# A change to a kernel

A Trainium2 kernel in Tile for eight cores. Each change is traced through the code before it is run; then its result is given, and at the end why.

## The reference

~~~python
import math
import jax, jax.numpy as jnp
from jax import lax
import numpy as np
D_MODEL = 1024
BATCH = 1
SEQ = 512
DEPTH = 1
CHUNK = 64
Q_BLOCK = 128
FOX_HEADS = 8
FOX_HEAD_DIM = 64
FOX_WIDTH = FOX_HEADS * FOX_HEAD_DIM
DIFF_HEADS = 4
DIFF_HALF_DIM = 64
DIFF_HEAD_DIM = 2 * DIFF_HALF_DIM
DIFF_WIDTH = DIFF_HEADS * DIFF_HEAD_DIM
MIX_WIDTH = FOX_WIDTH + DIFF_WIDTH
IN_COLS = 3 * FOX_WIDTH + FOX_HEADS + 3 * DIFF_WIDTH
PEER_HEADS = 8
PEER_N_KEYS = 128
PEER_N_EXPERTS = PEER_N_KEYS * PEER_N_KEYS
PEER_HALF_DIM = 128
PEER_QUERY_DIM = 2 * PEER_HALF_DIM
PEER_TOPK = 16
PEER_TOKEN_BLOCK = 128
RMS_EPS = 1e-6
kernel_name = "hybrid_fox_diffattn_peer_block"
def _rmsnorm(x, g):
    xf = x.astype(jnp.float32)
    y = xf * lax.rsqrt(jnp.mean(xf * xf, axis=-1, keepdims=True) + RMS_EPS)
    return (y * g.astype(jnp.float32)).astype(x.dtype)
def _alibi_slopes(n):
    return jnp.asarray([2.0 ** (-8.0 * (i + 1) / n) for i in range(n)], dtype=jnp.float32)
def _sweep(body, n_blocks):
    out = lax.map(body, jnp.arange(n_blocks))
    nb, b, h, qb, dv = out.shape
    return out.transpose(1, 0, 3, 2, 4).reshape(b, nb * qb, h * dv)
def _forgetting_attention(q, k, v, log_f):
    seq = q.shape[2]
    scale = FOX_HEAD_DIM ** -0.5
    c = jnp.cumsum(log_f, axis=-1)
    key_pos = jnp.arange(seq)
    def body(i):
        start = i * Q_BLOCK
        qb = lax.dynamic_slice_in_dim(q, start, Q_BLOCK, axis=2)
        cq = lax.dynamic_slice_in_dim(c, start, Q_BLOCK, axis=2)
        t = start + jnp.arange(Q_BLOCK)
        logits = (jnp.einsum('bhqd,bhkd->bhqk', qb, k).astype(jnp.float32) * scale
                  + (cq[..., :, None] - c[..., None, :]))
        mask = key_pos[None, :] <= t[:, None]
        p = jax.nn.softmax(jnp.where(mask, logits, -jnp.inf), axis=-1)
        return jnp.einsum('bhqk,bhkd->bhqd', p.astype(v.dtype), v)
    return _sweep(body, seq // Q_BLOCK)
def _differential_attention(q1, k1, q2, k2, v, lam, lambda_init, subln_g):
    seq = q1.shape[2]
    scale = DIFF_HALF_DIM ** -0.5
    slopes = _alibi_slopes(DIFF_HEADS)
    key_pos = jnp.arange(seq)
    def body(i):
        start = i * Q_BLOCK
        q1b = lax.dynamic_slice_in_dim(q1, start, Q_BLOCK, axis=2)
        q2b = lax.dynamic_slice_in_dim(q2, start, Q_BLOCK, axis=2)
        t = start + jnp.arange(Q_BLOCK)
        dist = jnp.abs(t[:, None] - key_pos[None, :]).astype(jnp.float32)
        alibi = -slopes[:, None, None] * dist[None]
        mask = (key_pos[None, :] // CHUNK) <= (t[:, None] // CHUNK)
        l1 = jnp.einsum('bhqd,bhkd->bhqk', q1b, k1).astype(jnp.float32) * scale + alibi
        l2 = jnp.einsum('bhqd,bhkd->bhqk', q2b, k2).astype(jnp.float32) * scale + alibi
        a1 = jax.nn.softmax(jnp.where(mask, l1, -jnp.inf), axis=-1)
        a2 = jax.nn.softmax(jnp.where(mask, l2, -jnp.inf), axis=-1)
        attn = a1 - lam * a2
        o = jnp.einsum('bhqk,bhkd->bhqd', attn.astype(v.dtype), v)
        return _rmsnorm(o, subln_g) * (1.0 - lambda_init)
    return _sweep(body, seq // Q_BLOCK)
def _peer(xn, w_q, sub_keys, u_tab, v_tab):
    b, s, d = xn.shape
    blocks = xn.reshape(-1, PEER_TOKEN_BLOCK, d)
    def body(xb):
        q = (xb @ w_q).reshape(PEER_TOKEN_BLOCK, PEER_HEADS, 2, PEER_HALF_DIM)
        sc = jnp.einsum('thpd,hpkd->thpk', q, sub_keys).astype(jnp.float32)
        s1, i1 = lax.top_k(sc[:, :, 0], PEER_TOPK)
        s2, i2 = lax.top_k(sc[:, :, 1], PEER_TOPK)
        cand = (s1[..., :, None] + s2[..., None, :]).reshape(PEER_TOKEN_BLOCK, PEER_HEADS, -1)
        cidx = (i1[..., :, None] * PEER_N_KEYS + i2[..., None, :]).reshape(PEER_TOKEN_BLOCK, PEER_HEADS, -1)
        top_s, pos = lax.top_k(cand, PEER_TOPK)
        eidx = jnp.take_along_axis(cidx, pos, axis=-1)
        g = jax.nn.softmax(top_s, axis=-1).astype(xb.dtype)
        u_sel = jnp.take(u_tab, eidx, axis=0)
        hid = jax.nn.gelu(jnp.einsum('thkd,td->thk', u_sel, xb), approximate=False) * g
        v_sel = jnp.take(v_tab, eidx, axis=0)
        return jnp.einsum('thk,thkd->td', hid, v_sel)
    return lax.map(body, blocks).reshape(b, s, d)
def setup_float32(seed: int = 0) -> dict:
    key = jax.random.key(0)
    ks = jax.random.split(key, 17)
    f32 = jnp.float32
    n = lambda k, shape, sc: jax.random.normal(k, shape, f32) * sc
    return {
        "x": n(ks[0], (BATCH, SEQ, D_MODEL), 1.0),
        "norm1_g": 1.0 + n(ks[1], (DEPTH, D_MODEL), 0.02),
        "w_in": n(ks[2], (DEPTH, D_MODEL, IN_COLS), D_MODEL ** -0.5),
        "b_f": 2.5 + n(ks[3], (DEPTH, FOX_HEADS), 0.5),
        "lambda_q1": n(ks[4], (DEPTH, DIFF_HALF_DIM), 0.1),
        "lambda_k1": n(ks[5], (DEPTH, DIFF_HALF_DIM), 0.1),
        "lambda_q2": n(ks[6], (DEPTH, DIFF_HALF_DIM), 0.1),
        "lambda_k2": n(ks[7], (DEPTH, DIFF_HALF_DIM), 0.1),
        "subln_g": 1.0 + n(ks[8], (DEPTH, DIFF_HEAD_DIM), 0.02),
        "w_out": n(ks[9], (DEPTH, MIX_WIDTH, D_MODEL), MIX_WIDTH ** -0.5),
        "norm2_g": 1.0 + n(ks[10], (DEPTH, D_MODEL), 0.02),
        "peer_w_q": n(ks[11], (DEPTH, D_MODEL, PEER_HEADS * PEER_QUERY_DIM), D_MODEL ** -0.5),
        "peer_sub_keys": n(ks[12], (DEPTH, PEER_HEADS, 2, PEER_N_KEYS, PEER_HALF_DIM), PEER_HALF_DIM ** -0.5),
        "peer_u": n(ks[13], (DEPTH, PEER_N_EXPERTS, D_MODEL), D_MODEL ** -0.5),
        "peer_v": n(ks[14], (DEPTH, PEER_N_EXPERTS, D_MODEL), 0.5),
        "final_g": 1.0 + n(ks[15], (D_MODEL,), 0.02),
    }
def reference_float32(x, norm1_g, w_in, b_f, lambda_q1, lambda_k1, lambda_q2, lambda_k2,
              subln_g, w_out, norm2_g, peer_w_q, peer_sub_keys, peer_u, peer_v, final_g):
    b, s, _ = x.shape
    split_pts = np.cumsum([FOX_WIDTH, FOX_WIDTH, FOX_WIDTH, FOX_HEADS, DIFF_WIDTH, DIFF_WIDTH])
    h = x
    for layer in range(DEPTH):
        xn = _rmsnorm(h, norm1_g[layer])
        proj = xn @ w_in[layer]
        qa, ka, va, fa, qb, kb, vb = jnp.split(proj, split_pts, axis=-1)
        heads_a = lambda t: t.reshape(b, s, FOX_HEADS, FOX_HEAD_DIM).transpose(0, 2, 1, 3)
        log_f = jax.nn.log_sigmoid((fa + b_f[layer]).astype(jnp.float32)).transpose(0, 2, 1)
        out_a = _forgetting_attention(heads_a(qa), heads_a(ka), heads_a(va), log_f)
        heads_b = lambda t: t.reshape(b, s, DIFF_HEADS, DIFF_HEAD_DIM).transpose(0, 2, 1, 3)
        qb_h, kb_h, vb_h = heads_b(qb), heads_b(kb), heads_b(vb)
        lambda_init = 0.8 - 0.6 * math.exp(-0.3 * layer)
        lam = (jnp.exp(jnp.sum(lambda_q1[layer].astype(jnp.float32) * lambda_k1[layer].astype(jnp.float32)))
               - jnp.exp(jnp.sum(lambda_q2[layer].astype(jnp.float32) * lambda_k2[layer].astype(jnp.float32)))
               + lambda_init)
        out_b = _differential_attention(
            qb_h[..., :DIFF_HALF_DIM], kb_h[..., :DIFF_HALF_DIM],
            qb_h[..., DIFF_HALF_DIM:], kb_h[..., DIFF_HALF_DIM:],
            vb_h, lam, lambda_init, subln_g[layer])
        mixed = jnp.concatenate([out_a, out_b], axis=-1)
        h = h + mixed @ w_out[layer]
        hn = _rmsnorm(h, norm2_g[layer])
        h = h + _peer(hn, peer_w_q[layer], peer_sub_keys[layer], peer_u[layer], peer_v[layer])
    return _rmsnorm(h, final_g)
_drawn_inputs = setup_float32
def setup_float32(seed=0):
    import zlib
    import numpy as np
    out = dict(_drawn_inputs(seed))
    spreads = {}
    factors = {}
    for name, (base, spread) in spreads.items():
        noise = np.random.default_rng([zlib.crc32(name.encode()), seed]).standard_normal(out[name].shape)
        drawn = base * np.exp(spread * noise) if base else spread * noise
        out[name] = __import__('jax').numpy.asarray(drawn.astype(out[name].dtype))
    for name, factor in factors.items():
        out[name] = (out[name] * factor).astype(out[name].dtype)
    return out
def setup_inputs():
    return {k: jnp.asarray(v).astype(jnp.bfloat16) for k, v in setup_float32(0).items()}
def reference(**inputs):
    out = reference_float32(**{k: v.astype(jnp.float32) for k, v in inputs.items()})
    return jax.tree.map(lambda v: v.astype(jnp.bfloat16), out)
~~~

## The kernel

This version passes the check below.

~~~python
from concourse import mybir
import concourse.bass as bass
import ml_dtypes
from contextlib import ExitStack
import numpy as np
ALU = mybir.AluOpType
AF = mybir.ActivationFunctionType
BF = mybir.dt.bfloat16
F32 = mybir.dt.float32
U32 = mybir.dt.uint32
F16 = mybir.dt.float16
EPS = 1e-6
BIG = 3e38
NEG = -1e30
ALL = [list(range(8))]
RECTS = ((0, 1, 16), (1, 2, 8), (2, 4, 5), (4, 8, 3), (8, 16, 1))
NCAND = sum((b - a) * n for a, b, n in RECTS)
def input_shard_spec():
    s = ("core_a", "core_b", "hbm")
    return {
        "b_f": (None, s),
        "w_out": (None, None, s),
        "norm2_g": (None, s),
        "peer_w_q": (None, None, s),
        "peer_sub_keys": (None, s, None, None, None),
        "peer_u": (None, s, None),
        "peer_v": (None, s, None),
    }
def _consts():
    bf = ml_dtypes.bfloat16
    t = np.arange(128)
    tri = np.where(t[None, :] >= t[:, None], -8.0, 0.0).astype(np.float32)
    neg = np.where(np.arange(128)[None, :] > np.arange(128)[:, None], NEG, 0.0).astype(bf)
    u = np.arange(128) % 16
    s = np.arange(128) // 16
    sel = np.zeros((128, 8, 128), np.float32)
    for k in range(8):
        for p in range(128):
            sel[p, k, 16 * k + p % 16] = 1.0
    exp8 = (s[None, :] == np.arange(8)[:, None]).astype(bf)
    dbias = np.zeros((8, 128, 768), np.float32)
    for r in range(8):
        head, par = r // 2, r % 2
        slope = 2.0 ** (-2 * (head + 1))
        for tile, off, n in ((par, 0, 256), (3 - par, 256, 512)):
            q = tile * 128 + np.arange(128)[:, None]
            k = np.arange(n)[None, :]
            b = -8.0 * slope * np.abs(q - k)
            dbias[r, :, off:off + n] = np.where(k // 64 <= q // 64, b, NEG)
    m2 = (u[:, None] == u[None, :]).astype(np.float32) / 1024.0
    cb = np.zeros((128, 384), bf)
    cb[:, 0:128] = np.eye(128)
    cb[:, 128:256] = neg
    cb[0:8, 256:384] = exp8
    return dict(cb=cb, tri=tri, m2=m2, sel=sel.astype(bf), dbias=dbias)
def kernel(tc, ins, outs):
    with tc.manual_schedule():
        _kernel(tc, ins, outs)
def _kernel(tc, ins, outs):
    nc = tc.nc
    V, S, T, P = nc.vector, nc.scalar, nc.tensor, nc.gpsimd
    dram = {k: nc.inline_tensor(v, name="c_" + k) for k, v in _consts().items()}
    X = mybir.AxisListType.X
    stack = ExitStack()
    block = {}
    def open_exchanges(dsts):
        stack.close()
        block["cc"] = stack.enter_context(tc.collective(replica_groups=ALL, shared_outs=dsts, sems=len(dsts)))
        block["n"] = 0
    def exchange(dst, src, pat, rearrange=False, **kw):
        cc = block["cc"]
        sem = cc.sems[block["n"]]
        block["n"] += 1
        kw["rearrange" if rearrange else "repeat"] = pat
        inc = cc.remote_dma_broadcast_einops(dst, src, remote_sem=sem, **kw)
        cc.wait_inc(sem, inc, acquire=[dst])
    AG = "R p f -> S p R f"
    with tc.sbuf_pool(name="sb", bufs=1) as sb, tc.psum_pool(name="ps", bufs=1) as ps:
        cnt = [0]
        def bank(tag="a", bufs=4, shape=(128, 512), dt=F32):
            cnt[0] += 1
            return ps.tile(list(shape), dt, name=f"ps{cnt[0]}", tag=tag, bufs=bufs)
        def f2(name, shape=(128, 512), dt=F32):
            cnt[0] += 1
            return sb.tile(list(shape), dt, name=f"{name}_{cnt[0]}", tag="f2", bufs=8)
        def big(name, shape=(128, 8, 512)):
            return sb.tile(list(shape), BF, name=name, tag="t8", bufs=4)
        def small(name, n, dt=F32, bufs=4):
            cnt[0] += 1
            return sb.tile([128, n], dt, name=f"{name}_{cnt[0]}", tag=name, bufs=bufs)
        xT = big("xT")
        cb = sb.tile([128, 384], BF, name="cb")
        S.dma_start(cb[:], dram["cb"][:, :])
        S.dma_start(xT[:], ins["x"][0], transpose=True)
        S.preload_act_table_set("natural_log_exp_and_others")
        rows = sb.tile([8, 128], BF, name="rows")
        P.dma_start(rows[:], ins["norm1_g"][0].rearrange("(k p) -> k p", p=128))
        pid = nc.sync.partition_id()
        warm = sb.tile([128, 512], BF, name="warm")
        V.memset(warm[:], 0.0)
        ones = sb.tile([128, 128], BF, name="ones")
        V.memset(ones[:], 1.0)
        mean1024 = sb.tile([128, 128], BF, name="mean1024")
        V.memset(mean1024[:], 1.0 / 1024)
        mean128 = sb.tile([128, 128], BF, name="mean128")
        V.memset(mean128[:], 1.0 / 128)
        warm_bank = ["g", 2]
        def keep_warm(n):
            junk = bank(*warm_bank)
            for _ in range(n):
                T.matmul(junk[:], lhsT=ones[:], rhs=warm[:], start=True, stop=True)
        pt_ = T.partition_id()
        sp0 = (pt_ % 2) * 128
        sp1 = 384 - (pt_ % 2) * 128
        keep_warm(4)
        ident, neg, exp8 = cb[:, 0:128], cb[:, 128:256], cb[0:8, 256:384]
        bfc = sb.tile([128, 1], BF, name="bfc")
        P.dma_start(bfc[:], ins["b_f"][0:1, :].to_broadcast([128, 1]))
        lamr = sb.tile([128, 4, 64], BF, name="lamr")
        for i, k in enumerate(("lambda_q1", "lambda_k1", "lambda_q2", "lambda_k2")):
            P.dma_start(lamr[:, i, :], ins[k][0:1, :].to_broadcast([128, 64]))
        rows2 = sb.tile([2, 128], BF, name="rows2")
        P.dma_start(rows2[0:1, :], ins["norm2_g"][0:1, :])
        P.dma_start(rows2[1:2, :], ins["subln_g"][0:1, :])
        fg8 = sb.tile([8, 128], BF, name="fg8")
        P.dma_start(fg8[:], ins["final_g"].rearrange("(k p) -> k p", p=128))
        W = sb.tile([128, 8, 577], BF, name="W", tag="w9", bufs=2)
        w = ins["w_in"][0]
        tri = sb.tile([128, 128], F32, name="tri")
        dmask = sb.tile([128, 768], F32, name="dmask", tag="eq", bufs=1)
        def load_w(*parts):
            for o, src, n in parts:
                nc.sync.dma_start(W[:, :, o:o + n], w[:, bass.ds(src, n)].rearrange("(k p) c -> p k c", p=128))
        load_w((576, pid + 1536, 1), (0, pid * 64, 64), (64, pid * 64 + 512, 64), (256, (pid // 2) * 128 + 2056, 128))
        nc.sync.dma_start(tri[:], dram["tri"][:, :])
        load_w((128, (pid // 2) * 128 + 1544, 128), (384, pid * 64 + 1024, 64), (448, (pid // 2) * 128 + 2568, 128))
        nc.sync.dma_start(dmask[:], dram["dbias"][bass.ds(pid, 1)].rearrange("a p f -> (a p) f"))
        skT = sb.tile([128, 256], BF, name="skT")
        nc.sync.dma_start(skT[:], ins["peer_sub_keys"][0, 0].rearrange("a k c -> (a k) c"), transpose=True)
        UT = [sb.tile([128, 8, 512], BF, name=f"UT{r}", tag="uv", bufs=5) for r in range(4)]
        def load_u(r, a=0, b=512):
            nc.sync.dma_start(UT[r][:, :, a:b], ins["peer_u"][0][r * 512 + a:r * 512 + b, :], transpose=True)
        load_u(0)
        load_u(1, 0, 256)
        wof = sb.tile([128, 8, 128], BF, name="wof")
        for t in range(2):
            nc.sync.dma_start(wof[t * 64:(t + 1) * 64], ins["w_out"][0][0:512, :].rearrange("(h p) c -> p h c", p=64))
        wod = sb.tile([128, 4, 128], BF, name="wod")
        nc.sync.dma_start(wod[:], ins["w_out"][0][512:1024, :].rearrange("(h p) c -> p h c", p=128))
        wq = sb.tile([128, 8, 256], BF, name="wq")
        def load_wq():
            V.memset(wq[:, :, 0:1], 0.0)
            nc.sync.dma_start(wq[:], ins["peer_w_q"][0].rearrange("(k p) c -> p k c", p=128))
        sel = sb.tile([128, 8, 128], BF, name="sel")
        m2 = sb.tile([128, 128], F32, name="m2")
        Vt = [sb.tile([128, 4, 1024], BF, name=f"Vt{r}", tag="uv", bufs=5) for r in range(4)]
        def load_v(r, tiles=range(4)):
            if r < 3:
                V.memset(Vt[r][:, tiles[0], 0:1], 0.0)
            for j in tiles:
                i = r * 4 + j
                nc.sync.dma_start(Vt[r][:, j, :], ins["peer_v"][0][i * 128:(i + 1) * 128, :])
            if r == 1:
                nc.sync.dma_start(sel[:], dram["sel"][:, :, :])
                nc.sync.dma_start(m2[:], dram["m2"][:, :])
        onef = sb.tile([128, 128], F32, name="onef")
        V.memset(onef[:], 1.0)
        vv = sb.tile([128, 4, 256], BF, name="vv")
        V.memset(vv[:, :, 0:64], 1.0)
        epst = sb.tile([128, 1], F32, name="epst")
        V.memset(epst[:], EPS)
        pv = V.partition_id()
        def rstd_of(out, mean_square):
            S.activation(out, mean_square, AF.Ln, bias=epst[0:out.shape[0], :])
            S.activation(out, out, AF.Exp, scale=-0.5)
        pt = bank("s", 2)
        T.matmul(pt[:, 0:8], lhsT=rows[:], rhs=ident[0:8, 0:8], start=True, stop=True)
        keep_warm(13)
        gcol = sb.tile([128, 10], F32, name="gcol")
        V.tensor_copy(gcol[:, 0:8], pt[:, 0:8])
        sq = big("sq")
        rbp = bank("s", 2)
        rb = f2("rb")
        xg = big("xg")
        def gain(k):
            V.tensor_scalar(xg[:, k, :], xT[:, k, :], gcol[:, k:k + 1], None, ALU.mult)
        def square(k, eng):
            if eng is S:
                S.activation(sq[:, k, :], xT[:, k, :], AF.Square)
            else:
                eng.tensor_tensor(sq[:, k, :], xT[:, k, :], xT[:, k, :], ALU.mult)
        for k in range(8):
            gain(k)
        for k in (6, 7):
            square(k, P)
        for k in range(8):
            if k < 4:
                square(k, S)
            elif k < 6:
                square(k, V)
        iotj = sb.tile([128, 128, 16], BF, name="iotj")
        P.iota(iotj[:], [[1, 128], [0, 16]], base=0, channel_multiplier=0, allow_small_or_imprecise_dtypes=True)
        iotc = sb.tile([128, NCAND, 16], BF, name="iotc")
        P.iota(iotc[:], [[1, NCAND], [0, 16]], base=0, channel_multiplier=0, allow_small_or_imprecise_dtypes=True)
        identf = sb.tile([128, 128], F32, name="identf")
        V.tensor_copy(identf[:], ident)
        ident16 = sb.tile([128, 128], F16, name="ident16")
        V.tensor_copy(ident16[:], ident)
        pqk = bank()
        pf = bank("g", 2)
        T.matmul(pf[:, 0:12], lhsT=ones[:], rhs=warm[:, 0:12], start=True, stop=False, skip_group_check=True)
        def forget(ks):
            for k in ks:
                for tt in range(4):
                    T.matmul(pf[:, tt:tt + 1], lhsT=xg[:, k, tt * 128:(tt + 1) * 128], rhs=W[:, k, 576:577], start=False,
                             stop=(k == 7), skip_group_check=True)
        def qk(ks):
            for k in ks:
                T.matmul(pqk[:], lhsT=W[:, k, 0:128], rhs=xg[:, k, :], start=(k == 0), stop=(k == 7))
        def sums(ks):
            for k in ks:
                for tt in range(4):
                    T.matmul(pf[:, 8 + tt:9 + tt], lhsT=sq[:, k, tt * 128:(tt + 1) * 128], rhs=mean1024[:, 0:1], start=False,
                             stop=(k == 5), skip_group_check=True)
        forget((0, 1))
        sums((0,))
        forget((2, 3))
        sums((1,))
        forget((4, 5))
        sums((6, 2))
        forget((6, 7))
        qk(range(1))
        sums((3, 7, 4, 5))
        rc = sb.tile([128, 4], F32, name="rc")
        rstd_of(rc[:], pf[:, 8:12])
        scratch = sb.tile([128, 2304], F32, name="scratch", tag="w9", bufs=2)
        gate, cpr = scratch[:, 0:512], scratch[:, 512:1024]
        zf = sb.tile([128, 4], F32, name="zf")
        V.tensor_tensor(zf[:], pf[:, 0:4], rc[:], ALU.mult)
        V.tensor_scalar(zf[:], zf[:], bfc[:, 0:1], None, ALU.add)
        az = sb.tile([128, 4], F32, name="az")
        V.scalar_tensor_tensor(az[:], zf[:], -1.0, zf[:], ALU.mult, ALU.max)
        S.activation(az[:], az[:], AF.Exp, scale=-1.0)
        S.activation(az[:], az[:], AF.Ln, bias=1.0)
        dgr = scratch[:, 1280:1792].rearrange("p (a f) -> p a f", a=4)
        dgh = dgr.bitcast(BF).rearrange("p a (c f) -> p a c f", c=2)
        for t in range(4):
            V.tensor_scalar(dgh[:, t, 0, :], identf[:], rc[:, t:t + 1], None, ALU.mult)
        for t in range(4):
            V.scalar_tensor_tensor(dgh[:, t, 1, :], identf[:], rc[:, t:t + 1], dgh[:, t, 0, :], ALU.mult, ALU.subtract)
        def project_in(p, o, ks=range(8)):
            for k in ks:
                T.matmul(p[:], lhsT=W[:, k, o:o + 128], rhs=xg[:, k, :], start=(k == 0), stop=(k == 7))
        qk(range(1, 8))
        pdk, pdq = bank(), bank()
        project_in(pdk, 256, range(4))
        for t in range(4):
            for c in range(2):
                T.matmul(rbp[:, t * 128:(t + 1) * 128], lhsT=ones[:], rhs=dgh[:, t, c, :], start=(c == 0), stop=(c == 1))
        S.activation(rb[:], rbp[:], AF.Copy)
        project_in(pdk, 256, range(4, 8))
        qT = sb.tile([64, 512], BF, name="qT")
        kT = sb.tile([64, 512], BF, name="kT")
        sgcol = sb.tile([128, 1], F32, name="sgcol")
        lamt = sb.tile([128, 1], F32, name="lamt")
        lam = lamt[:, 0:1]
        lj = scratch[:, 1024:1152].rearrange("p (a b) -> p a b", a=2)
        l2 = sb.tile([128, 2], F32, name="l2")
        for i in range(2):
            P.tensor_tensor(lj[:, i, :], lamr[:, 2 * i, :], lamr[:, 2 * i + 1, :], ALU.mult)
        V.tensor_reduce(l2[:], lj, X, ALU.add)
        for t, o in enumerate((sp0, sp1)):
            for k in range(8):
                T.matmul(pdq[:, t * 128:(t + 1) * 128], lhsT=W[:, k, 128:256], rhs=xg[:, k, bass.ds(o, 128)], start=(k == 0), stop=(k == 7))
        pt2 = bank("g", 2)
        T.matmul(pt2[:, 0:2], lhsT=rows2[:], rhs=ident[0:2, 0:2], start=True, stop=True)
        lf = sb.tile([128, 8], F32, name="lf")
        V.scalar_tensor_tensor(lf[:, 0:4], zf[:], 0.0, az[:], ALU.min, ALU.subtract)
        V.tensor_scalar(lf[:, 5:6], lf[:, 0:1], -8.0, None, ALU.mult)
        for i in (1, 2):
            V.scalar_tensor_tensor(lf[:, 5 + i:6 + i], lf[:, i:i + 1], -8.0, lf[:, 4 + i:5 + i], ALU.mult, ALU.add)
        for tt in range(4):
            sl = slice(tt * 128, (tt + 1) * 128)
            if tt % 2:
                S.activation(cpr[:, sl], tri[:], AF.Identity, scale=lf[:, tt:tt + 1], bias=lf[:, 4 + tt:5 + tt])
            else:
                V.tensor_scalar(cpr[:, sl], tri[:], lf[:, tt:tt + 1], lf[:, 4 + tt:5 + tt] if tt else 0.0, ALU.mult, ALU.add)
        V.tensor_tensor(qT[:], pqk[0:64, :], rb[0:64, :], ALU.mult)
        V.tensor_tensor(kT[:], pqk[64:128, :], rb[64:128, :], ALU.mult)
        kd = sb.tile([128, 512], BF, name="kd")
        V.tensor_tensor(kd[:], pdk[:], rb[:], ALU.mult)
        qd = sb.tile([128, 2, 128], BF, name="qd")
        sl0 = (pv % 2) * 128
        sl1 = 384 - (pv % 2) * 128
        V.tensor_tensor(qd[:, 0, :], pdq[:, 0:128], rb[:, bass.ds(sl0, 128)], ALU.mult)
        V.tensor_tensor(qd[:, 1, :], pdq[:, 128:256], rb[:, bass.ds(sl1, 128)], ALU.mult)
        V.tensor_copy(gcol[:, 8:10], pt2[:, 0:2])
        V.tensor_scalar(sgcol[:], gcol[:, 9:10], 1.0 - 0.2, None, ALU.mult)
        S.activation(l2[:], l2[:], AF.Exp)
        nb2 = {"a": 4, "s": 2, "g": 2}
        fsp, fes, dsp, dps, dfs, dgs_, tps, pvs = {}, {}, {}, {}, {}, {}, {}, {}
        pT0 = sb.tile([128, 3, 128], BF, name="pT0", tag="Gs", bufs=2)
        pT1 = sb.tile([128, 4, 2, 128], BF, name="pT1", tag="Gs", bufs=2)
        def val(tt, tag):
            pvs[tt] = bank(tag, nb2[tag])
            for k in range(8):
                T.matmul(pvs[tt][:, 0:192], lhsT=xg[:, k, tt * 128:(tt + 1) * 128], rhs=W[:, k, 384:576], start=(k == 0), stop=(k == 7))
        def val_out(tt):
            S.activation(vv[:, tt, 64:256], pvs[tt][:, 0:192], AF.Copy, scale=rc[:, tt:tt + 1])
        def fox_scores(tt, tag):
            n = (tt + 1) * 128
            fsp[tt] = sp = bank(tag, nb2[tag])
            T.matmul(sp[:, 0:n], lhsT=qT[:, tt * 128:n], rhs=kT[:, 0:n], start=True, stop=False, skip_group_check=True)
            T.matmul(sp[:, tt * 128:n], lhsT=ident, rhs=neg, start=False, stop=True, skip_group_check=True)
        def diff_scores(s_, n, tag):
            for c in range(2):
                dsp[s_, c] = bank(tag, nb2[tag])
                T.matmul(dsp[s_, c][:, 0:n], lhsT=qd[c * 64:(c + 1) * 64, s_, :], rhs=kd[c * 64:(c + 1) * 64, 0:n], start=True, stop=True)
        def fox_max(tt):
            n = (tt + 1) * 128
            e = f2(f"ef{tt}")
            st = small("st", 4, bufs=8)
            V.tensor_tensor_reduce(out=e[:, 0:n], in0=fsp[tt][:, 0:n], in1=gate[:, 0:n], scale=-0.125, scalar=BIG, op0=ALU.add, op1=ALU.min,
                                   accum_out=st[:, 0:1])
            fes[tt] = e, st
        def fox_exp(tt):
            n = (tt + 1) * 128
            e, st = fes[tt]
            fes[tt] = pb = small("pb", 512, BF, 4)
            S.activation(pb[:, 0:n], e[:, 0:n], AF.Exp, scale=-1.0, bias=st[:, 0:1])
        def diff_max(s_, c, n, off):
            e = f2(f"ed{s_}{c}")
            st = small("st", 4, bufs=8)
            V.tensor_tensor_reduce(out=e[:, 0:n], in0=dsp[s_, c][:, 0:n], in1=dmask[:, off:off + n], scale=-0.125, scalar=BIG,
                                   op0=ALU.add, op1=ALU.min, accum_out=st[:, 0:1])
            dfs[s_, c] = e, st
        def diff_exp(s_, c, n):
            e, st = dfs[s_, c]
            dps[s_, c] = p = f2(f"pd{s_}{c}", (128, 512), F16)
            S.activation(p[:, 0:n], e[:, 0:n], AF.Exp, scale=-1.0, bias=st[:, 0:1], accum_out=st[:, 1:2])
        def diff_scale(s_):
            for c in range(2):
                st = dfs[s_, c][1]
                V.reciprocal(st[:, 2:3], st[:, 1:2])
                dgs_[s_, c] = d = small("dg16", 128, F16, 4)
                if c:
                    V.tensor_tensor(st[:, 2:3], st[:, 2:3], lam, ALU.mult)
                V.tensor_scalar(d[:], ident16[:], st[:, 2:3], None, ALU.mult)
        def fox_transpose(tt, tp, o):
            for kb in range(tt + 1):
                T.transpose(tp[:, o + kb, :], fes[tt][:, kb * 128:(kb + 1) * 128], ident)
        exs = [sb.tile([128, 256], BF, name=f"exs{h}") for h in range(2)]
        exg = [sb.tile([128, 8, 256], BF, name=f"exg{h}", tag="Gr", bufs=4) for h in range(2)]
        ops, pds, ods, rsds, osqs = {}, {}, {}, {}, {}
        def fox_av(h, tag):
            ops[h] = op = bank(tag, nb2[tag])
            if h == 0:
                T.matmul(op[:, 0:256], lhsT=vv[:, 0, 0:128], rhs=pT0[:, 0:2, :], start=True, stop=False, skip_group_check=True)
                T.matmul(op[:, 128:256], lhsT=vv[:, 1, 0:128], rhs=pT0[:, 2, :], start=False, stop=True, skip_group_check=True)
            else:
                for kb in range(4):
                    lo = 0 if kb < 3 else 1
                    T.matmul(op[:, lo * 128:256], lhsT=vv[:, kb, 0:128], rhs=pT1[:, kb, lo:2, :], start=(kb == 0), stop=(kb == 3),
                             skip_group_check=True)
        def fox_inv(h):
            op = ops[h]
            oz = sb.tile([128, 256], F32, name=f"oz{h}", tag="oz", bufs=1)
            S.activation(oz[64:128, 0:256], op[0:64, 0:256], AF.Ln)
            S.activation(oz[64:128, 0:256], oz[64:128, 0:256], AF.Exp, scale=-1.0)
            ops[h] = op, oz
        def fox_norm(h):
            op, oz = ops[h]
            for t in range(2):
                sl = slice(t * 128, (t + 1) * 128)
                V.tensor_tensor(exs[h][t * 64:(t + 1) * 64, 0:128], op[64:128, sl], oz[64:128, sl], ALU.mult)
        def diff_transpose(s_, n, tag):
            tps[s_] = tp = bank(tag, nb2[tag], (128, 4, 128))
            for kb in range(n // 128):
                for c in range(2):
                    T.matmul(tp[:, kb, :], lhsT=dps[s_, c][:, kb * 128:(kb + 1) * 128], rhs=dgs_[s_, c][:], start=(c == 0), stop=(c == 1))
        def diff_out(s_, n):
            nb = n // 128
            pds[s_] = pd = sb.tile([128, 4, 128], BF, name=f"pd{s_}", tag="pd", bufs=2)
            V.tensor_copy(pd[:, 0:nb, :], tps[s_][:, 0:nb, :])
        def diff_av(s_, n, tag):
            nb = n // 128
            ods[s_] = od = bank(tag, nb2[tag])
            for kb in range(nb):
                T.matmul(od[:, 0:128], lhsT=vv[:, kb, 128:256], rhs=pds[s_][:, kb, :], start=(kb == 0), stop=(kb == nb - 1))
        def diff_square(s_, tag):
            osq = sb.tile([128, 128], BF, name=f"osq{s_}")
            S.activation(osq[:], ods[s_][:, 0:128], AF.Square)
            osqs[s_] = ssp = bank(tag, nb2[tag])
            T.matmul(ssp[:, 0:128], lhsT=mean128[:], rhs=osq[:], start=True, stop=True)
        def diff_rstd(s_):
            rsds[s_] = rsd = sb.tile([128, 128], F32, name=f"rsd{s_}")
            rstd_of(rsd[:], osqs[s_][:, 0:128])
        def diff_norm(s_):
            V.scalar_tensor_tensor(exs[s_][:, 128:256], ods[s_][:, 0:128], sgcol[:, 0:1], rsds[s_][:], ALU.mult, ALU.mult)
        hs, hts = f2("hs"), f2("hts")
        hgx = [sb.tile([128, 260], BF, name=f"hgx{h}") for h in range(2)]
        hgT = big("hgT", (128, 2, 8, 260))
        hnT = big("hnT")
        rs2 = sb.tile([128, 4], F32, name="rs2")
        rc2 = sb.tile([128, 4], F32, name="rc2")
        qhi = sb.tile([128, 2, 2, 256], BF, name="qhi")
        qlo = sb.tile([128, 2, 2, 256], BF, name="qlo")
        def project(h):
            hl = slice(h * 256, (h + 1) * 256)
            hp = [bank(), bank()]
            for r in range(8):
                for t in range(2):
                    T.matmul(hp[t][:, 0:128], lhsT=wof[t * 64:(t + 1) * 64, r, :], rhs=exg[h][t * 64:(t + 1) * 64, r, 0:128],
                             start=(r == 0), stop=False)
            for t in range(2):
                for r in range(8):
                    if (r % 2 if h == 0 else 1 - r % 2) == t:
                        T.matmul(hp[t][:, 0:128], lhsT=wod[:, r // 2, :], rhs=exg[h][:, r, 128:256], start=False, stop=(r >= 6))
                tl = slice(h * 256 + t * 128, h * 256 + (t + 1) * 128)
                V.tensor_tensor(hs[:, tl], hp[t][:, 0:128], xT[:, bass.ds(pv, 1), tl].rearrange("p a f -> p (a f)"), ALU.add)
            V.tensor_scalar(hgx[h][:, 0:256], hs[:, hl], gcol[:, 8:9], None, ALU.mult)
        def project_out(h):
            hl = slice(h * 256, (h + 1) * 256)
            hsq = sb.tile([128, 256], BF, name=f"hsq{h}")
            S.activation(hsq[:], hs[:, hl], AF.Square)
            sp2 = bank("s" if h == 0 else "g", 2)
            for t in range(2):
                T.matmul(sp2[:, t:t + 1], lhsT=hsq[:, t * 128:(t + 1) * 128], rhs=mean1024[:, 0:1], start=True, stop=True)
            V.tensor_copy(hgx[h][:, 256:258], sp2[:, 0:2])
            V.tensor_tensor(hgx[h][:, 258:260], sp2[:, 0:2], hgx[h][:, 256:258], ALU.subtract)
            exchange(hgT[:, h], hgx[h][:], AG)
        def residual(h):
            hl = slice(h * 256, (h + 1) * 256)
            htp = bank("g", 2)
            for t in range(2):
                T.transpose(htp[:, t * 128:(t + 1) * 128], hs[:, h * 256 + t * 128:h * 256 + (t + 1) * 128], identf[:])
            S.activation(hts[:, hl], htp[:, 0:256], AF.Copy)
        rbps, qps = {}, {}
        rbs = f2("rbs")
        def renorm_a(h):
            cl = slice(2 * h, 2 * h + 2)
            V.tensor_reduce(rs2[:, cl], hgT[:, h, :, 256:260].rearrange("p r (a c) -> p c r a", a=2), mybir.AxisListType.XY, ALU.add)
            rstd_of(rs2[:, cl], rs2[:, cl])
            dgs = f2("dgs", (128, 2, 2, 128), BF)
            for t in range(2):
                r = rs2[:, 2 * h + t:2 * h + t + 1]
                V.tensor_scalar(dgs[:, t, 0, :], identf[:], r, None, ALU.mult)
                V.scalar_tensor_tensor(dgs[:, t, 1, :], identf[:], r, dgs[:, t, 0, :], ALU.mult, ALU.subtract)
            rbps[h] = dgs
        def queries(h):
            qps[h] = qp = bank("a", 4, (128, 2, 256))
            for p in range(2):
                for k in range(8):
                    T.matmul(qp[:, p, :], lhsT=wq[:, k, p * 128:(p + 1) * 128], rhs=hgT[:, h, k, 0:256], start=(k == 0), stop=(k == 7))
        def rows_out(h):
            hl = slice(h * 256, (h + 1) * 256)
            dgs = rbps[h]
            rbp2 = bank("g", 2)
            for t in range(2):
                for c in range(2):
                    T.matmul(rbp2[:, t * 128:(t + 1) * 128], lhsT=ones[:], rhs=dgs[:, t, c, :], start=(c == 0), stop=(c == 1))
            S.activation(rbs[:, hl], rbp2[:, 0:256], AF.Copy)
            hn = sb.tile([128, 256], BF, name=f"hn{h}")
            V.scalar_tensor_tensor(hn[:], hs[:, hl], gcol[:, 8:9], rbp2[:, 0:256], ALU.mult, ALU.mult)
            exchange(hnT[:, :, hl], hn[:], AG)
        def queries_out(h):
            S.activation(qhi[:, h], qps[h][:], AF.Copy)
            V.tensor_tensor(qlo[:, h], qps[h][:], qhi[:, h], ALU.subtract)
        scs = []
        def scores(pair):
            sc = bank("s", 2, (128, 2, 2, 128))
            scs.append(sc)
            for h in range(2):
                sl = slice(h * 128, (h + 1) * 128)
                for p in range(2):
                    T.matmul(sc[:, h, p, :], lhsT=qhi[:, pair, p, sl], rhs=skT[:, p * 128:(p + 1) * 128], start=True, stop=False)
                    T.matmul(sc[:, h, p, :], lhsT=qlo[:, pair, p, sl], rhs=skT[:, p * 128:(p + 1) * 128], start=False, stop=True)
        st_ = [dict() for _ in range(4)]
        def route_a(qq):
            d = st_[qq]
            sc = scs[qq // 2][:, qq % 2]
            m = sb.tile([128, 2, 16], F32, name=f"m{qq}", tag="m", bufs=2)
            ix = sb.tile([128, 2, 16], U32, name=f"ix{qq}", tag="ix", bufs=2)
            tmp = sb.tile([128, 2, 128], F32, name=f"tm{qq}", tag="tm", bufs=2)
            for p in range(2):
                V.max(m[:, p, 0:8], sc[:, p, :])
            for p in range(2):
                V.match_replace(tmp[:, p, :], m[:, p, 0:8], sc[:, p, :], -BIG)
            for p in range(2):
                V.max_index(ix[:, p, 0:8], m[:, p, 0:8], sc[:, p, :])
            yield
            for p in range(2):
                V.max(m[:, p, 8:16], tmp[:, p, :])
            for p in range(2):
                V.max_index(ix[:, p, 8:16], m[:, p, 8:16], tmp[:, p, :])
            ca = small("ca", NCAND, bufs=2)
            ce = small("ce", NCAND, bufs=2)
            cd = sb.tile([128, 2, 16], F32, name=f"cd{qq}", tag="cd", bufs=2)
            def rects(eng, dst, src):
                o = 0
                for a, b, n in RECTS:
                    eng.tensor_tensor(dst[:, o:o + (b - a) * n].rearrange("p (a n) -> p a n", n=n),
                                      src[:, 0, a:b].unsqueeze(2).to_broadcast([128, b - a, n]),
                                      src[:, 1, 0:n].unsqueeze(1).to_broadcast([128, b - a, n]), ALU.add)
                    o += (b - a) * n
            rects(V, ca, m)
            yield
            tv = small("tv", 16, bufs=2)
            ti = small("ti", 16, U32, 2)
            ca2 = small("ca2", NCAND, bufs=2)
            V.max(tv[:, 0:8], ca[:])
            V.match_replace(ca2[:], tv[:, 0:8], ca[:], -BIG)
            V.max_index(ti[:, 0:8], tv[:, 0:8], ca[:])
            V.max(tv[:, 8:16], ca2[:])
            dd = sb.tile([128, 4, 16], F32, name=f"d{qq}", tag="d", bufs=2)
            V.max_index(ti[:, 8:16], tv[:, 8:16], ca2[:])
            yield
            V.tensor_scalar(cd[:, 0, :], ix[:, 0, :], 128.0, None, ALU.mult)
            V.tensor_copy(cd[:, 1, :], ix[:, 1, :])
            rects(P, ce, cd)
            V.tensor_scalar(dd[:, 0, :], tv[:], tv[:, 0:1], None, ALU.subtract)
            S.activation(dd[:, 1, :], dd[:, 0, :], AF.Tanh, scale=rc2[:, qq:qq + 1])
            tf = small("tf", 16, BF, 2)
            V.tensor_copy(tf[:], ti[:])
            eq = sb.tile([128, NCAND, 16], BF, name=f"eq{qq}", tag="eqb", bufs=1)
            V.tensor_tensor(eq[:], iotc[:], tf[:].unsqueeze(1).to_broadcast([128, NCAND, 16]), ALU.is_equal)
            ep = sb.tile([128, NCAND, 16], F32, name=f"ep{qq}", tag="eq", bufs=1)
            P.tensor_tensor(ep[:], eq[:], ce[:].unsqueeze(2).to_broadcast([128, NCAND, 16]), ALU.mult)
            z = small("z", 2, bufs=2)
            pk = sb.tile([128, 3, 16], BF, name=f"pk{qq}", tag="pk", bufs=2)
            V.tensor_scalar(dd[:, 2, :], dd[:, 1, :], -1.0, 1.0, ALU.mult, ALU.add)
            V.reciprocal(dd[:, 2, :], dd[:, 2, :])
            V.scalar_tensor_tensor(dd[:, 3, :], dd[:, 1, :], 1.0, dd[:, 2, :], ALU.add, ALU.mult, accum_out=z[:, 0:1])
            V.reciprocal(z[:, 1:2], z[:, 0:1])
            V.tensor_scalar(pk[:, 2, :], dd[:, 3, :], z[:, 1:2], None, ALU.mult)
            d.update(ep=ep, pk=pk)
        routes = [route_a(q) for q in range(4)]
        def finish_routes(qq):
            for _ in routes[qq]:
                pass
        def route_b(qq):
            ep, pk = st_[qq]["ep"], st_[qq]["pk"]
            code = small("co", 16, U32, 2)
            with nc.allow_low_precision(reason="one nonzero integer below 2**14 per row"):
                V.tensor_reduce(code[:], ep[:].rearrange("p c k -> p k c"), X, ALU.add)
            ij = sb.tile([128, 2, 16], U32, name=f"ij{qq}", tag="ij", bufs=2)
            V.tensor_scalar(ij[:, 0, :], code[:], 7, None, ALU.logical_shift_right)
            V.tensor_scalar(ij[:, 1, :], code[:], 127, None, ALU.bitwise_and)
            V.tensor_copy(pk[:, 0:2, :], ij[:])
        hid = [big("hid0"), big("hid1")]
        def hidden(i):
            hh = bank()
            for k in range(8):
                T.matmul(hh[:], lhsT=UT[i // 4][:, k, (i % 4) * 128:(i % 4 + 1) * 128], rhs=hnT[:, k, :], start=(k == 0), stop=(k == 7))
            S.activation(hid[i // 8][:, i % 8, :], hh[:], AF.Gelu)
        NRAW = 3
        raw = {}
        def hidden_raw(i, h):
            if h == 0:
                raw[i] = bank()
            for k in range(8):
                T.matmul(raw[i][:, h * 256:(h + 1) * 256], lhsT=UT[i // 4][:, k, (i % 4) * 128:(i % 4 + 1) * 128], rhs=hgT[:, h, k, 0:256],
                         start=(k == 0), stop=(k == 7))
        def hidden_out(i):
            t = f2("hr")
            V.tensor_tensor(t[:], raw[i][:], rbs[:], ALU.mult)
            S.activation(hid[i // 8][:, i % 8, :], t[:], AF.Gelu)
        cp = bank("s", 2)
        T.matmul(cp[:], lhsT=onef[:], rhs=cpr, start=True, stop=True)
        S.activation(gate, cp[:], AF.Copy)
        diff_scores(0, 256, "g")
        diff_max(0, 0, 256, 0)
        diff_exp(0, 0, 256)
        diff_max(0, 1, 256, 0)
        diff_exp(0, 1, 256)
        fox_scores(0, "a")
        fox_scores(1, "a")
        fox_max(0)
        fox_exp(0)
        fox_max(1)
        fox_exp(1)
        diff_scores(1, 512, "a")
        val(0, "s")
        val(1, "s")
        V.scalar_tensor_tensor(lam, l2[:, 1:2], -(0.8 - 0.6), l2[:, 0:1], ALU.add, ALU.subtract)
        diff_scale(0)
        diff_max(1, 0, 512, 256)
        val_out(0)
        val_out(1)
        diff_exp(1, 0, 512)
        tp0 = bank("a", 4, (128, 4, 128), BF)
        diff_transpose(0, 256, "a")
        fox_transpose(0, tp0, 0)
        fox_transpose(1, tp0, 1)
        fox_scores(2, "a")
        fox_scores(3, "s")
        V.tensor_copy(pT0[:], tp0[:, 0:3, :])
        diff_out(0, 256)
        diff_av(0, 256, "g")
        fox_av(0, "g")
        diff_max(1, 1, 512, 256)
        fox_max(2)
        diff_square(0, "s")
        fox_inv(0)
        diff_rstd(0)
        val(2, "a")
        val(3, "a")
        keep_warm(1)
        fox_max(3)
        fox_norm(0)
        diff_norm(0)
        diff_exp(1, 1, 512)
        open_exchanges([exg[0][:], exg[1][:], hgT[:, 0], hgT[:, 1], hnT[:, :, 0:256], hnT[:, :, 256:512]])
        exchange(exg[0][:], exs[0][:], AG)
        fox_exp(2)
        diff_scale(1)
        fox_exp(3)
        val_out(2)
        val_out(3)
        diff_transpose(1, 512, "a")
        tp2 = bank("a", 4, (128, 4, 128), BF)
        fox_transpose(2, tp2, 0)
        tp3 = bank("s", 2, (128, 4, 128), BF)
        fox_transpose(3, tp3, 0)
        keep_warm(1)
        diff_out(1, 512)
        S.activation(pT1[:, 0:3, 0, :], tp2[:, 0:3, :], AF.Copy)
        V.tensor_copy(pT1[:, :, 1, :], tp3[:])
        load_wq()
        project(0)
        diff_av(1, 512, "g")
        fox_av(1, "g")
        diff_square(1, "s")
        project_out(0)
        fox_inv(1)
        diff_rstd(1)
        fox_norm(1)
        diff_norm(1)
        exchange(exg[1][:], exs[1][:], AG)
        residual(0)
        keep_warm(2)
        renorm_a(0)
        V.tensor_scalar(rc2[:, 0:2], rs2[:, 0:2], 0.5, None, ALU.mult)
        queries(0)
        project(1)
        queries_out(0)
        hidden_raw(0, 0)
        rows_out(0)
        project_out(1)
        load_v(0, range(2))
        hidden_raw(1, 0)
        residual(1)
        scores(0)
        hidden_raw(2, 0)
        renorm_a(1)
        next(routes[0])
        queries(1)
        rows_out(1)
        V.tensor_scalar(rc2[:, 2:4], rs2[:, 2:4], 0.5, None, ALU.mult)
        queries_out(1)
        next(routes[0])
        hidden_raw(0, 1)
        hidden_raw(1, 1)
        hidden_raw(2, 1)
        scores(1)
        S.preload_act_table_set("gelu_and_others")
        for i in range(NRAW):
            hidden_out(i)
        load_u(1, 256, 512)
        load_u(2)
        load_u(3)
        def send_routes(qq):
            tp = bank("s" if qq == 3 else "g", 2, (128, 4, 128), BF)
            T.transpose(tp[0:48, 0, :], st_[qq]["pk"][:].rearrange("p a b -> p (a b)"), ident)
            pkT = sb.tile([48, 128], BF, name=f"pkT{qq}", tag="pkT", bufs=2)
            S.activation(pkT[:], tp[0:48, 0, :], AF.Copy)
            own = owns[qq]
            exchange(own[:].rearrange("p a b -> p (a b)"), pkT[:], "R (w k) (S u) -> S (R k) (w u)", True, sizes=dict(u=16, k=16))
            st_[qq]["own"] = own
        def onehots(qq):
            own = st_[qq]["own"]
            def bc(i):
                return own[:, i, :].unsqueeze(1).to_broadcast([128, 128, 16])
            AB = sb.tile([128, 2, 128, 16], BF, name=f"AB{qq}", tag="w9", bufs=2)
            A, B = AB[:, 0], AB[:, 1]
            V.tensor_tensor(A, iotj[:], bc(0), ALU.is_equal)
            V.tensor_tensor(B, iotj[:], bc(1), ALU.is_equal)
            V.tensor_tensor(A, A, bc(2), ALU.mult)
            st_[qq]["AB"] = (A, B)
        def gates(qq, cs):
            A, B = st_[qq]["AB"]
            if 0 in cs:
                st_[qq]["Gs"] = sb.tile([128, 128, 16], BF, name=f"Gs{qq}", tag="Gs", bufs=2)
            Gs = st_[qq]["Gs"]
            for c in cs:
                gp = bank(*(("a", 4) if c % 2 else ("g", 2)), (128, 4, 128))
                for u in range(4):
                    T.matmul(gp[:, u, :], lhsT=B[:, :, c * 4 + u], rhs=A[:, :, c * 4 + u], start=True, stop=True)
                S.activation(Gs[:, :, c * 4:(c + 1) * 4], gp[:].rearrange("p u i -> p i u"), AF.Copy)
            if 3 in cs:
                Gr = Grs[qq]
                exchange(Gr[:], Gs[:].rearrange("p (c i) u -> p c (i u)", c=8), "R p S f -> S p R f", True)
                st_[qq]["Gr"] = Gr
        def gate_hidden(qq, z):
            gv = st_[qq]["Gr"][:].rearrange("p R (i u) -> p i R u", u=16)
            hv = hid[z][:, :, qq * 128:(qq + 1) * 128].rearrange("p i (R u) -> p i R u", R=8)
            V.tensor_tensor(hv, hv, gv[:, z * 8:(z + 1) * 8], ALU.mult)
        def outputs(qq, half, between=None):
            sl = slice(qq * 128, (qq + 1) * 128)
            if half == 0:
                st_[qq]["os"] = f2("os", (128, 1024), BF)
                st_[qq]["rv"] = rvs[qq]
            osb, rv = st_[qq]["os"], st_[qq]["rv"]
            lo = half * 512
            for n in ((256, 128, 128) if qq == 3 and half == 1 else (512,)):
                hl = slice(lo, lo + n)
                ov = bank()
                for i in range(16):
                    if between and i == 3:
                        between()
                    T.matmul(ov[:, 0:n], lhsT=hid[i // 8][:, i % 8, sl], rhs=Vt[i // 4][:, i % 4, hl], start=(i == 0), stop=(i == 15))
                S.activation(osb[:, hl], ov[:, 0:n], AF.Copy)
                if qq == 3:
                    exchange(rv[:, hl], osb[:, hl], "R (S u) d -> S (R u) d", True, sizes=dict(u=16))
                lo += n
            if qq < 3 and half == 1:
                exchange(rv[:].rearrange("p (r d) -> p r d", r=8), osb[:], "R (S u) (s d) -> S (s u) R d", True, sizes=dict(u=16, s=8))
        def finish_a(qq):
            rv = st_[qq]["rv"]
            s2 = small("s2", 2, bufs=2)
            jk = small("jk", 128, BF, 2)
            h2 = small("h2", 128, bufs=2)
            if qq < 3:
                V.tensor_reduce(h2[:], rv[:].rearrange("p (r d) -> p d r", r=8), X, ALU.add)
                V.tensor_tensor(h2[:], h2[:], hown[:, qq, :], ALU.add)
                V.tensor_tensor_reduce(out=jk[:], in0=h2[:], in1=h2[:], scale=1.0, scalar=0.0, op0=ALU.mult, op1=ALU.add, accum_out=s2[:, 0:1])
            else:
                pr = bank("s", 2)
                T.matmul(pr[:, 0:128], lhsT=identf[:], rhs=hown[:, qq, :], start=True, stop=False)
                for s in range(8):
                    if s == 4:
                        finish_b(2)
                    T.matmul(pr[:, 0:128], lhsT=sel[:, s, :], rhs=rv[:, s * 128:(s + 1) * 128], start=False, stop=(s == 7))
                S.activation(jk[:], pr[:, 0:128], AF.Square, accum_out=s2[:, 0:1])
                V.tensor_tensor(h2[:], pr[:, 0:128], fgs[:], ALU.mult)
            st_[qq].update(h2=h2, s2=s2)
        def finish_b(qq):
            sl = slice(qq * 128, (qq + 1) * 128)
            h2, s2 = st_[qq]["h2"], st_[qq]["s2"]
            pm = bank("g" if qq == 3 else "s", 2)
            T.matmul(pm[:, 0:1], lhsT=m2[:], rhs=s2[:, 0:1], start=True, stop=True)
            rstd_of(s2[:, 1:2], pm[:, 0:1])
            y = small("y", 128, BF, 2)
            if qq == 3:
                S.activation(y[:], h2[:], AF.Copy, scale=s2[:, 1:2])
            else:
                V.scalar_tensor_tensor(y[:], h2[:], s2[:, 1:2], fgs[:], ALU.mult, ALU.mult)
            yg = ygs[qq]
            exchange(yg[:], y[:], "R (s u) d -> S (R u) (s d)", sizes=dict(u=16))
            nc.sync.dma_start(outs[0][0][sl, :], yg[:])
        fgp = bank("g", 2)
        T.matmul(fgp[:, 0:128], lhsT=exp8, rhs=fg8[:], start=True, stop=True)
        fgs = sb.tile([128, 128], F32, name="fgs")
        S.activation(fgs[:], fgp[:, 0:128], AF.Copy)
        hown = sb.tile([128, 4, 128], F32, name="hown")
        owns = [sb.tile([128, 3, 16], BF, name=f"own{q}") for q in range(4)]
        Grs = [sb.tile([128, 8, 256], BF, name=f"Gr{q}", tag="Gr", bufs=4) for q in range(4)]
        rvs = [sb.tile([128, 1024], BF, name=f"rv{q}") for q in range(4)]
        ygs = [sb.tile([128, 1024], BF, name=f"yg{q}") for q in range(4)]
        flat = "p a b -> p (a b)"
        def hid_range(a, b):
            for i in range(a, b):
                hidden(i)
        finish_routes(0)
        next(routes[1])
        hid_range(NRAW, 5)
        route_b(0)
        hid_range(5, 6)
        finish_routes(1)
        open_exchanges([hown[:].rearrange(flat), owns[0][:].rearrange(flat), owns[1][:].rearrange(flat), Grs[0][:],
                        owns[2][:].rearrange(flat), Grs[1][:], owns[3][:].rearrange(flat), rvs[0][:], Grs[2][:], rvs[1][:], Grs[3][:],
                        ygs[0][:], rvs[2][:], ygs[1][:], rvs[3][:, 0:512], rvs[3][:, 512:768], ygs[2][:], rvs[3][:, 768:896], rvs[3][:, 896:1024],
                        ygs[3][:]])
        exchange(hown[:].rearrange("p a b -> p (a b)"), hts[:], "R (S u) f -> S (R u) f", True, sizes=dict(u=16))
        send_routes(0)
        next(routes[2])
        hid_range(6, 9)
        route_b(1)
        load_v(0, range(2, 4))
        load_v(1)
        send_routes(1)
        onehots(0)
        load_v(2)
        hid_range(9, 11)
        next(routes[2])
        gates(0, (0, 1))
        finish_routes(2)
        hid_range(11, 12)
        load_v(3)
        gates(0, (2, 3))
        route_b(2)
        onehots(1)
        next(routes[3])
        hid_range(12, 14)
        send_routes(2)
        hid_range(14, 15)
        gates(1, (0, 1))
        hid_range(15, 16)
        gates(1, (2, 3))
        gate_hidden(0, 0)
        onehots(2)
        gate_hidden(0, 1)
        next(routes[3])
        outputs(0, 0)
        gates(2, (0, 1))
        for z in range(2):
            gate_hidden(1, z)
        finish_routes(3)
        S.preload_act_table_set("natural_log_exp_and_others")
        route_b(3)
        outputs(0, 1)
        gates(2, (2, 3))
        outputs(1, 0, lambda: send_routes(3))
        onehots(3)
        for z in range(2):
            gate_hidden(2, z)
        finish_a(0)
        outputs(1, 1)
        gates(3, (0, 1))
        gates(3, (2, 3))
        outputs(2, 0, lambda: finish_b(0))
        for z in range(2):
            gate_hidden(3, z)
        outputs(2, 1)
        finish_a(1)
        outputs(3, 0)
        finish_b(1)
        finish_a(2)
        outputs(3, 1)
        finish_a(3)
        finish_b(3)
        stack.close()
~~~

## The check

Each version is built for the chip and then run in the instruction-level simulator with its race detector on. The run must end, and the outputs must be finite and agree with the reference within bounds. A version can fail by a data race, a semaphore race, a deadlock, NaN or inf, wrong values, a read of memory that it has not written, or a refusal by the build. The simulator fills memory that was never written with NaN and refuses most reads of bytes that still belong to an earlier tile. Tile gives a tile its slot at its first write; tiles of one tag take their slots in the order in which the code first writes them, while other ready work may be reordered; a deadlock over slots is found when the kernel is built. The race detector takes semaphore waits and drains, with what follows from them, as order. Queue order serves between TensorE's matmuls and transposes, except in the row-tile case below; on another engine it does not order a compute instruction's write after an earlier compute instruction's read, whatever the distance. It also counts as data races, when nothing orders them, two engines on one PSUM bank and 32-partition quadrant, reads included; two matmuls from different row tiles of one tiling mode into one bank and quadrant; and two Pool instructions in which different Q7 cores both read or both write the same 16 partitions, the cores being counted from each operand's start partition. A wait on an engine's compute instruction covers its earlier compute instructions. Most reads of SBUF or PSUM bytes last written under another tensor's name are refused, padding included.

## Change 1, to the kernel above

~~~diff
--- before.py
+++ after.py
@@ -422,13 +422,13 @@
         def project_out(h):
             hl = slice(h * 256, (h + 1) * 256)
             hsq = sb.tile([128, 256], BF, name=f"hsq{h}")
-            S.activation(hsq[:], hs[:, hl], AF.Square)
             sp2 = bank("s" if h == 0 else "g", 2)
             for t in range(2):
-                T.matmul(sp2[:, t:t + 1], lhsT=hsq[:, t * 128:(t + 1) * 128], rhs=mean1024[:, 0:1], start=True, stop=True)
-            V.tensor_copy(hgx[h][:, 256:258], sp2[:, 0:2])
-            V.tensor_tensor(hgx[h][:, 258:260], sp2[:, 0:2], hgx[h][:, 256:258], ALU.subtract)
-            exchange(hgT[:, h], hgx[h][:], AG)
+                tl = slice(t * 128, (t + 1) * 128)
+                S.activation(hsq[:, tl], hs[:, h * 256 + t * 128:h * 256 + (t + 1) * 128], AF.Square)
+                T.matmul(sp2[:, t:t + 1], lhsT=hsq[:, tl], rhs=mean1024[:, 0:1], start=True, stop=True)
+            V.tensor_copy(hgx[h][:, 256:260].bitcast(F32), sp2[:, 0:2])
+            exchange(hgT[:, h].bitcast(F32), hgx[h][:].bitcast(F32), AG)
         def residual(h):
             hl = slice(h * 256, (h + 1) * 256)
             htp = bank("g", 2)
@@ -439,7 +439,7 @@
         rbs = f2("rbs")
         def renorm_a(h):
             cl = slice(2 * h, 2 * h + 2)
-            V.tensor_reduce(rs2[:, cl], hgT[:, h, :, 256:260].rearrange("p r (a c) -> p c r a", a=2), mybir.AxisListType.XY, ALU.add)
+            V.tensor_reduce(rs2[:, cl], hgT[:, h, :, 256:260].bitcast(F32).rearrange("p r c -> p c r"), X, ALU.add)
             rstd_of(rs2[:, cl], rs2[:, cl])
             dgs = f2("dgs", (128, 2, 2, 128), BF)
             for t in range(2):
@@ -615,6 +615,7 @@
         fox_exp(2)
         diff_scale(1)
         fox_exp(3)
+        load_wq()
         val_out(2)
         val_out(3)
         diff_transpose(1, 512, "a")
@@ -626,12 +627,11 @@
         diff_out(1, 512)
         S.activation(pT1[:, 0:3, 0, :], tp2[:, 0:3, :], AF.Copy)
         V.tensor_copy(pT1[:, :, 1, :], tp3[:])
-        load_wq()
         project(0)
         diff_av(1, 512, "g")
         fox_av(1, "g")
+        project_out(0)
         diff_square(1, "s")
-        project_out(0)
         fox_inv(1)
         diff_rstd(1)
         fox_norm(1)
@@ -643,10 +643,10 @@
         V.tensor_scalar(rc2[:, 0:2], rs2[:, 0:2], 0.5, None, ALU.mult)
         queries(0)
         project(1)
+        hidden_raw(0, 0)
+        project_out(1)
         queries_out(0)
-        hidden_raw(0, 0)
         rows_out(0)
-        project_out(1)
         load_v(0, range(2))
         hidden_raw(1, 0)
         residual(1)
~~~

### Trace

1. Hunks in order.
 - `project_out`: Square of `hs` into `hsq` in two 128-column halves, each followed by its matmul into `sp2`. The bf16 hi/lo pair becomes `V.tensor_copy(hgx[h][:, 256:260].bitcast(F32), sp2[:, 0:2])`, and the exchange uses F32 views.
 - `renorm_a`: reduces an F32 view over X into `rs2`.
 - `load_wq()`: moved before `val_out(2)` (V memset, SP load of `wq`).
 - `project_out(0)`: before `diff_square(1, "s")` (PSUM tag "s").
 - `hidden_raw(0, 0)` and `project_out(1)`: before `queries_out(0)` and `rows_out(0)` (tags "a" and "g", exchange semaphores).

2. Halved Square. For h=1, t=0 it reads `hs` 256:384 and writes `hsq` 0:128; t=1 reads 384:512 and writes 128:256. Each matmul reads exactly the half just written. Both are start=True into columns 0 and 1 of one bank. The second start clears bits but not data, by the Trainium skill on PSUM, and neither column accumulates. Column 0 therefore survives until the V copy.

3. Is the F32 store legal? `hgx` has 260 bf16, 520 bytes. Columns 256:260 begin at byte 512 and form two fp32 words, aligned relative to the padded tile. V reads one PSUM fp32 operand and writes SBUF. Columns 0:256 come from `V.tensor_scalar(hgx[h][:, 0:256], ...)` in `project`, columns 256:260 from the copy, so all 520 bytes are written before the send under the name hgx.

4. Do both exchange sides agree? The source is [128,130] F32. The destination `hgT[:, h]` is [128,8,260] bf16, seen as [128,8,130]. The h=1 base is 8·260·2 = 4160 bytes, a multiple of 4; a row step is 520 bytes. AG maps f=130 to f=130 with R=8. Both sides are F32, so there is no cast, and bf16 pairs travel as bits. A pair would look NaN only if its high half were inf or NaN, and the data is finite.
 `shared_outs` lists `hgT[:, 0]` as bf16 while acquire gets the F32 view. The helper's matching is not printed. `rvs[0]` is already listed flat and exchanged through a rearranged view, so identical shape is not required; for dtype nothing printed decides. This remains a small risk.

5. The reduce. `hgT[:, h, :, 256:260].bitcast(F32)` is [128,8,2]; rearranged it is [128,2,8], and X leaves [128,2], the shape of `rs2[:, cl]`. Formerly elements 256,257 were the high parts for t=0,1 and 258,259 the low parts; now word 0 is t=0 and word 1 is t=1. The sum over eight cores keeps its meaning, with the full fp32 value. `queries` still reads bf16 columns 0:256, the same bytes.

6. `load_wq` earlier. `wq` is untagged with its own slot; its first reader is `queries(0)`. The memset and the load overlap, and Tile adds the wait for that write pair. No exchange call is crossed. V's memset waits for nothing from later code.

7. Tag "s", two slots: ..., `fox_scores(3)`, `diff_square(0)`, `tp3`, then now `sp2(0)`, `ssp(1)`, `scores(0)`. `sp2(0)` can take the slot freed by `diff_rstd(0)`, `ssp(1)` the one freed by the `pT1` copy from `tp3`; both readers are earlier in code. Is there a queue cycle? S Square needs the V adds in `project(0)`, which need T's `project(0)`; T's `sp2` needs S; V's copy needs T. Every arrow points back in code, so none closes.

8. Tag "g": `od`, `op`, `htp(0)`, junk, then `sp2(1)`, `rbp2(0)`, `htp(1)`. `sp2(1)` waits for the S copy in `residual(0)`, `rbp2(0)` needs only junk's matmuls done, and `htp(1)` waits for V's copy of `sp2(1)`. All precede.
 Tag "a", four slots: `qp(0)`, two of `project(1)`, `raw[0]`. All four are live with `qp(0)` unread, and `raw[0]` takes a bank `project(0)` released. `raw[1]` follows `queries_out(0)` in code, and `project(1)`'s banks are read by its V adds, so it does not stall.

9. Semaphores go by call: exg0, hgT0, exg1, hgT1, hnT0, hnT1; formerly hnT0 came before hgT1. Six calls meet six semaphores, the order is the same on every core, and `sem` is taken by count rather than destination. `rows_out(0)` uses `dgs` from `renorm_a(0)`, and `hgx[1]` does not depend on it. The first reader of hgT1, `renorm_a(1)`, still comes after its exchange.

10. Weighing: no order is lost, no slot wait points forward, and shapes and values agree. The riskiest new access is the F32 view in `exchange(hgT[:, h].bitcast(F32), hgx[h][:].bitcast(F32), AG)`. It is closed by the even 260-element row and by `cc.wait_inc(sem, inc, acquire=[dst])` acquiring the same bytes. The forecast is a pass, with a builder refusal of the view as the remaining doubt.

Verdict before the run: it passes the check (chance of passing: 83 in 100).

### Result

The version passed the check.

## Why change 1 passed

A near version produced NaN or inf:

~~~text
concourse.bass_interp.WorkerFailure: Worker process crashed during simulation: 3 (exit code 1), 7 (exit code 1)
Worker 3 raised bass_rust.NonfiniteError: hgx0_390 has 1 nan elements, 0.0030048076923076925%
(The other workers' errors are in this exception's `raised`, and on stderr.)
~~~

From that version to this one:

~~~diff
--- before.py
+++ after.py
@@ -429,5 +429,5 @@
                 T.matmul(sp2[:, t:t + 1], lhsT=hsq[:, tl], rhs=mean1024[:, 0:1], start=True, stop=True)
             V.tensor_copy(hgx[h][:, 256:260].bitcast(F32), sp2[:, 0:2])
-            exchange(hgT[:, h], hgx[h][:], AG)
+            exchange(hgT[:, h].bitcast(F32), hgx[h][:].bitcast(F32), AG)
         def residual(h):
             hl = slice(h * 256, (h + 1) * 256)
~~~

The easiest place to break is the new payload in `hgx`. `V.tensor_copy(hgx[h][:, 256:260].bitcast(F32), sp2[:, 0:2])` puts two fp32 sums per partition into a bf16 tile. Read as bf16, the low half of each word is arbitrary mantissa bits, and an all-ones exponent field there is a NaN, or an inf if the bits below it are zero, although the fp32 number is finite.

The near version sent the tile as `exchange(hgT[:, h], hgx[h][:], AG)`. Its message reports `hgx0_390 has 1 nan elements`, and 0.0030048% is 1 of 128·260 = 33280 bf16 elements. The message prints no column; a low half of a sum is the likely one. Worker 3 is quoted; worker 7 also crashed, but its error is not printed.

The passing line, `exchange(hgT[:, h].bitcast(F32), hgx[h][:].bitcast(F32), AG)`, makes the same 520 bytes 130 fp32 words. The sums are then finite. A word of two bf16 values takes its exponent from one bf16 half, which is finite, so it is finite too.

On the receiving side `renorm_a` reads `256:260` through `bitcast(F32)`, and the bf16 readers `queries` and `hidden_raw` stop at column 256. No bf16 read of the sums remains. The rule, that finiteness is tested in the dtype of the access, comes from the message and the differing line.

On a chip. No chip run of this version is shown, and a pass in the simulator leaves that open.

The trace in hindsight. The forecast was right. Step 4 decided it: "Both sides are F32, so there is no cast, and bf16 pairs travel as bits", with finite high halves. Step 5 adds that the sums are read as F32 and `queries` reads only columns 0:256.

What is missing is the opposite view: no step asks what the fp32 sums look like as bf16, which is the near version's failure, and step 10 credits the even row and `acquire=[dst]` instead of the F32 dtype of the send.

Step 4's doubt over `shared_outs` listing `hgT[:, 0]` as bf16 rested on unprinted helper code; the pass settles that the build accepts it. The pass also bears out the slot and semaphore recounts of steps 7 to 9 in the simulator.

To carry over. When fp32 values are packed into a bf16 tile by a bitcast, check that no later read of those bytes, the exchange's source included, uses the bf16 view, since half of a finite fp32 word can be a bf16 NaN.
